# A change to a kernel

A Trainium2 kernel in raw Bass. Each change is traced through the code before it is run; then its result is given, and at the end why.

## The inputs

From the reference program:

~~~python
D_MODEL = 1024
BATCH = 1
SEQ = 256
DEPTH = 2
DEC_BATCH = 8
DEC_SEQ = 4
PAST_LEN = 2048
PAGE_SIZE = 128
N_A_LAYERS = (DEPTH + 1) // 2
N_B_LAYERS = DEPTH // 2
N_VRES = max(N_B_LAYERS - 1, 0)
CHUNK = 128
A_WIDTH = 2 * D_MODEL
A_GROUPS = 8
A_GROUP_DIM = A_WIDTH // A_GROUPS
HEAD_DIM = 64
N_HEADS = D_MODEL // HEAD_DIM
LORA_W = 64
LORA_A = 64
LORA_V = 32
LORA_G = 160
D_FF = 2816
N_EXPERTS = 8
TOP_K = 2
RMS_EPS = 1e-6
LN_EPS = 1e-5
GN_EPS = 64e-5
kernel_name = "gmlp_chunk_rwkv7_hybrid_step"
~~~

The reference program's inputs, by name, type and shape:

~~~text
x_prompt: float32 [1, 256, 1024]
x_sample: float32 [8, 4, 1024]
state_shift: float32 [1, 8, 1024]
state_wkv: float32 [1, 8, 16, 64, 64]
norm_mix_g: float32 [2, 1024]
norm_ffn_g: float32 [2, 1024]
norm_out_g: float32 [1024]
a_w_in: float32 [1, 1024, 4096]
a_b_in: float32 [1, 4096]
a_ln_g: float32 [1, 2048]
a_ln_b: float32 [1, 2048]
a_w_s: float32 [1, 8, 128, 128]
a_b_s: float32 [1, 8, 128]
a_w_out: float32 [1, 2048, 1024]
b_mu: float32 [1, 6, 1024]
b_w_rkv: float32 [1, 3, 1024, 1024]
b_w0: float32 [1, 1024]
b_w1: float32 [1, 1024, 64]
b_w2: float32 [1, 64, 1024]
b_a0: float32 [1, 1024]
b_a1: float32 [1, 1024, 64]
b_a2: float32 [1, 64, 1024]
b_v0: float32 [0, 1024]
b_v1: float32 [0, 1024, 32]
b_v2: float32 [0, 32, 1024]
b_g1: float32 [1, 1024, 160]
b_g2: float32 [1, 160, 1024]
b_k_k: float32 [1, 1024]
b_k_a: float32 [1, 1024]
b_r_k: float32 [1, 16, 64]
b_lnx_g: float32 [1, 1024]
b_lnx_b: float32 [1, 1024]
b_w_out: float32 [1, 1024, 1024]
f_w_gate: float32 [1, 1024, 2816]
f_w_up: float32 [1, 1024, 2816]
f_w_down: float32 [1, 2816, 1024]
m_router: float32 [1, 1024, 8]
m_w_gate: float32 [1, 8, 1024, 2816]
m_w_up: float32 [1, 8, 1024, 2816]
m_w_down: float32 [1, 8, 2816, 1024]
~~~

## The kernel

This version passes the check below. Parts that the changes do not touch are left out, as marked.

~~~python
from contextlib import ExitStack
import concourse.bass as bass
from concourse import mybir
ALU = mybir.AluOpType
ACT = mybir.ActivationFunctionType
AX_X = mybir.AxisListType.X
F32 = mybir.dt.float32
F32R = mybir.dt.float32r
I32 = mybir.dt.int32
U32 = mybir.dt.uint32
P = 128
D, DC = 1024, 8
NP_, NB, NS = 256, 8, 4
SMP = NB * NS
T = NP_ + SMP
TILES = ((0, 128), (128, 128), (256, 32))
AW, AC = 2048, 16
G = 8
FF, FC = 2816, 22
H, HD = 16, 64
LW, LG = 64, 160
E_, CAP = 8, 96
# ... lines 23 to 27 left out
RING = 4
MRING = 8
ARENA = 49328
FRING = 3
HRING = 3
EPIECES = 33
ALL = E_ * EPIECES
def trunk_kernel(nc, a, out):
    with ExitStack() as ctx:
        def sb(name, shape, dt=F32):
            return ctx.enter_context(nc.sbuf_tensor(name, shape, dt))
        def sem(name):
            return ctx.enter_context(nc.semaphore(name))
        banks = [ctx.enter_context(nc.psum_tensor(f"bank{i}", [P, 512], F32)) for i in range(8)]
        xT = sb("xT", [P, DC, T])
# ... lines 43 to 45 left out
        ident = sb("ident", [P, P])
        ones = sb("ones", [P, P])
        halves = sb("halves", [P, P])
        eps = sb("eps", [P, 3])
        rt = sb("rt", [P, T])
        rinv = sb("rinv", [P, T])
        with nc.sbuf_tensor("arena", [P, ARENA], F32) as arena:
# ... lines 53 to 60 left out
            sgF = sbf("sgF", [P, 4, T], F32)
            hfF = sbf("hfF", [P, 4, T], F32)
# ... lines 63 to 81 stand in the diff
        def tokens(off, chunks=DC):
            return view(off, chunks * T, "p (c t) -> p c t", c=chunks)
        def slot(i, pattern, parts=P, n=SLOT, off=0, **kw):
            return view(i * SLOT + off, n, pattern, parts=parts, **kw)
        B = [RING * SLOT + DC * T * k for k in range(10)]
# ... lines 87 to 96 left out
        def vcol(name, c):
            return vec[:, col[name] + c:col[name] + c + 1]
# ... lines 99 to 116 left out
        QR = view(B[4], 2 * DC * T, "p (c r t) -> p c r t", c=DC, r=2)
# ... lines 118 to 159 left out
        h3T = tokens(B[8])
        def eview(off, n, pattern=None, parts=P, **kw):
            return view(off, n, pattern, parts=parts, mem=emem, **kw)
        tri = eview(0, P)
        slots_i = eview(128, CAP)
        exp_i = eview(224, E_)
        rbase = 256
        def rt3(k, dt=F32):
            v_ = eview(rbase + 32 * k, 27, "p (i e) -> p i e", i=3)
            return v_ if dt is F32 else v_.bitcast(dt)
        logit, top, topi, topf = rt3(0), rt3(1), rt3(2, U32), rt3(3)
# ... lines 171 to 176 stand in the diff
            v_tr v_evac v_aggr v_std v_rstd v_norm mix_ready mix_add mix_done ao_ready ffg_ready ffu_ready
            sg_ready hf_ready fd_ready masks memz last_cols last_tr last_rows shift_out xx_ready mx_ready
            lo1_ready lo1_done lo2_ready lo2_done kvr_ready kvr_done kk_raw kk_sq kn_ready kn_root kk_chain
# ... lines 180 to 191 stand in the diff
        w_in = a["a_w_in"][0].rearrange("(k p) n -> p k n", p=P)
# ... lines 193 to 226 left out
        for q in range(4):
            piece([(lambda s: slot(s, "p (k n) -> p k n", k=DC), w[:, :, 256 * q:256 * q + 256])],
                  "wo_ready", 2 * q + 2)
        sums, arrival = [0] * RING, []
# ... lines 231 to 236 stand in the diff
        def f_used(n):
            return ("ffu_ready" if n % 2 else "ffg_ready", n - n % 2 + 2) if n < 22 else ("fd_ready", n - 21)
        def norm_pe(k, sq):
            for c in range(DC):
                nc.tensor.wait_ge(S["sq_ready"], DC * k + c + 1)
                mm = nc.tensor.matmul(banks[6][:, 0:T], ones[:, :], sq[:, c, :],
                                      start=(c == 0), stop=(c == DC - 1))
            mm.then_inc(S["norm_sum"], 1)
        def norm_act(k, sq):
# ... lines 246 to 249 left out
            nc.scalar.activation(rt[:, :], banks[6][:, 0:T], ACT.Sqrt, bias=eps[:, 0:1],
                                 scale=1.0 / D).then_inc(S["rms_ready"], 1)
# ... lines 252 to 290 left out
        def expert_load(sp, rd, g):
            e, i = g // EPIECES, g % EPIECES
            if i < 20:
                w = a["m_w_up" if i % 4 >= 2 else "m_w_gate"][0, e].rearrange("(k p) n -> p k n", p=P)
                src = w[:, 4 * (i % 2):4 * (i % 2) + 4, 512 * (i // 4):512 * (i // 4) + 512]
                dst = ering[:, g % MRING, :].rearrange("p (k n) -> p k n", k=4)
            elif i < 22:
                w = a["m_w_up" if i == 21 else "m_w_gate"][0, e].rearrange("(k p) n -> p k n", p=P)
                src = w[:, :, 2560:FF]
                dst = ering[:, g % MRING, :].rearrange("p (k n) -> p k n", k=DC)
            else:
                src = a["m_w_down"][0].rearrange("e (r p k) n -> (e r) p (k n)", k=2, p=P)[e * 11 + (i - 22)]
# ... lines 303 to 309 stand in the diff
        def q_wait(eng, what, p, nth=0):
            for name, order in (("q_pe", Q_PE), ("q_act", Q_ACT), ("q_dve", Q_DVE)):
# ... lines 312 to 315 left out
        HID_AT = (6, 10, 14, 18, 21, 23)
# ... lines 317 to 323 stand in the diff
            return slice(64 * h2, 64 * h2 + 64)
        def bc(ap, axis, shape):
            return ap.unsqueeze(axis).to_broadcast(shape)
        block = ctx.enter_context(nc.Block())
        @block.sync
        def _(sp):
            sp.dma_start(xtok[:, 0, :], a["x_prompt"][0, 0:128, :]).then_inc(S["x_in"], 16)
            sp.dma_start(xtok[:, 1, :], a["x_prompt"][0, 128:256, :]).then_inc(S["x_in"], 16)
            sp.dma_start(xtok[0:SMP, 2, :], a["x_sample"].rearrange("b t d -> (b t) d")).then_inc(S["x_in"], 16)
            def stream(lo, hi):
                for n in range(lo, hi):
                    if n >= RING:
                        _, name, value = pieces[n - RING]
# ... lines 337 to 347 left out
            for st in steps:
# ... lines 349 to 358 left out
                if st[0] == "q_out":
                    p = st[1]
                    q_wait(sp, "q_oc", p, 1)
# ... lines 362 to 364 left out
            sp.wait_ge(S["st_row"], 2)
            for h2 in range(2):
                sp.dma_start(out["wkv_prompt"][0, 0].rearrange("(c h) i j -> h i c j", h=2)[h2],
                             wkvo[64 * h2:64 * h2 + 64, :, 64 * h2:64 * h2 + 64]).then_inc(S["st_out"], 16)
# ... lines 369 to 392 stand in the diff
            count = [0]
            def step(ins):
                count[0] += 1
                ins.then_inc(S["pool_order"], 1)
                pool.wait_ge(S["pool_order"], count[0])
            step(g.memset(ident[:, :], 0.0))
            g.affine_select(out=ident[:, :], in_=ident[:, :], compare_op=ALU.not_equal, fill=1.0, base=0,
                            pattern=[[-1, P]], channel_multiplier=1).then_inc(S["const"], 1)
            g.memset(ones[:, :], 1.0).then_inc(S["const"], 1)
# ... lines 402 to 409 left out
            g.affine_select(out=wsT, in_=wsT, compare_op=ALU.is_ge, fill=0.0, base=0,
                            pattern=[[0, G], [1, P]], channel_multiplier=-1).then_inc(S["ws_masked"], 1)
# ... lines 412 to 475 left out
            step(g.affine_select(out=tri, in_=tri, compare_op=ALU.is_gt, fill=0.0, base=0,
                                 pattern=[[1, P]], channel_multiplier=-1))
            g.iota(slots_i, pattern=[[1, CAP]], base=0, channel_multiplier=0,
                   allow_small_or_imprecise_dtypes=True).then_inc(S["r_const"], 1)
            g.iota(exp_i, pattern=[[1, E_]], base=0, channel_multiplier=0,
# ... lines 481 to 486 stand in the diff
            for name, n in VEC_ROWS:
                src = a[name]
                flat = {"b_mu": lambda: src.rearrange("a i (c p) -> (a i c) p", p=P),
# ... lines 490 to 501 left out
            for b in range(NB):
                t0 = NP_ + NS * b
# ... lines 504 to 666 left out
            for c in range(DC):
                act.wait_ge(S["gn_yc"], c + 1)
                s_.activation(rkT[:, c, :], yT[:, c, :], ACT.Square).then_inc(S["gn_sq"], 1)
            act.wait_ge(S["st_out"], 32)
            for c in range(DC):
                act.wait_ge(S["gn_var"], c + 1)
                s_.activation(t1T[:, c, :], banks[4 + c % 2][:, 0:T], ACT.Sqrt, bias=eps[:, 2:3], scale=1.0 / HD) \
# ... lines 674 to 708 stand in the diff
                        e_result(rd, e - 1)
                    if i in SILU_AT:
                        q = SILU_AT.index(i)
                        act.wait_ge(S["e_piece"], rd * ALL + g)
                        if not main(rd) or 6 * e + q:
                            act.wait_ge(S["e_he"], rd * 6 * E_ + (6 * e + q))
                        w = 512 if q < 5 else 256
                        s_.activation(sgE[:, 0:w], banks[0][0:CAP, 0:w], ACT.Silu).then_inc(S["e_sg"], 1)
                    if i in HID_AT:
                        q = HID_AT.index(i)
                        nb = 4 if q < 5 else 2
# ... lines 720 to 751 stand in the diff
            dve.wait_ge(S["tr_ready"], 1)
            v.tensor_copy(vec[:, 0:VEC_N], banks[7][:, 0:VEC_N]).then_inc(S["vec_ready"], 1)
            for c in range(DC):
                dve.wait_ge(S["tr_ready"], c + 2)
                v.tensor_copy(xT[:, c, :], banks[c % 2][:, 0:T]).then_inc(S["xt_ready"], 1)
            for hf in range(2):
                dve.wait_ge(S["ws_tr"], hf + 1)
# ... lines 759 to 888 left out
            v.tensor_tensor(QR[:, :, 0, :], QR[:, :, 0, :], dT, ALU.mult).then_inc(S["scaled"], 1)
            dve.wait_ge(S["exp_ready"], 3)
            v.tensor_tensor(aT, aT, t1T, ALU.mult).then_inc(S["scaled"], 1)
# ... lines 892 to 899 left out
            v.tensor_tensor(kT, kT, t1T, ALU.mult).then_inc(S["scaled"], 1)
# ... lines 901 to 903 left out
            v.tensor_tensor(QR[:, :, 1, :], QR[:, :, 1, :], kkT, ALU.mult).then_inc(S["scaled"], 1)
# ... lines 905 to 961 left out
                    v.tensor_copy(XXq[:, :, 1, :], bc(ident[0:SMP, 0:SMP], 1, [SMP, 2, SMP])).then_inc(S["q_dve"], 1)
# ... lines 963 to 988 left out
            for c in range(DC):
# ... lines 990 to 997 left out
                dve.wait_ge(S["r_chain"], 3 * c + 3)
                dve.wait_ge(S["g_ready"], c + 1)
                v.tensor_tensor(yT[:, c, :], banks[6 + c % 2][:, 0:T], yT[:, c, :], ALU.mult).then_inc(S["yg_ready"], 1)
            for c in range(DC):
                dve.wait_ge(S["wo_ready"], c + 1)
                v.tensor_tensor(xT[:, c, :], banks[c % 4][:, 0:T], xT[:, c, :], ALU.add).then_inc(S["xt_ready"], 1)
            norm_dve(3, col["norm_ffn_g"] + 8, tokens(B[8]))
            chain = [3 * DC]
            def link(ins):
# ... lines 1007 to 1013 stand in the diff
                link(v.max(out=top[0:n, i, 0:8], in_=logit[0:n, i, 0:8]))
                v.tensor_tensor(wts[0:n, i, 0:1], top[0:n, i, 1:2], top[0:n, i, 0:1], ALU.subtract).then_inc(S["r_e"], 1)
                link(v.max_index(out=topi[0:n, i, 0:8], in_max=top[0:n, i, 0:8], in_values=logit[0:n, i, 0:8]))
                link(v.tensor_copy(topf[0:n, i, 0:2], topi[0:n, i, 0:2]))
# ... lines 1018 to 1078 stand in the diff
                        e_result(rd, e - 1)
                    if i in MULT_AT:
                        q = MULT_AT.index(i)
                        w = 512 if q < 5 else 256
                        dve.wait_ge(S["e_piece"], rd * ALL + g)
                        dve.wait_ge(S["e_sg"], rd * 6 * E_ + (6 * e + q + 1))
                        if not main(rd) or 6 * e + q >= 2:
                            dve.wait_ge(S["e_htr"], rd * 6 * E_ + (6 * e + q - 1))
                        v.tensor_tensor(hS[:, q % 2, 0:w], banks[1][0:CAP, 0:w], sgE[:, 0:w], ALU.mult) \
                            .then_inc(S["e_he"], 1)
                    if i in HID_AT:
                        q = HID_AT.index(i)
                        nb = 4 if q < 5 else 2
                        dve.wait_ge(S["e_hh"], rd * 6 * E_ + (6 * e + q + 1))
# ... lines 1093 to 1127 stand in the diff
            pe.wait_ge(S["const"], 7)
# ... lines 1129 to 1545 left out
            pe.wait_ge(S["h_ready"], 4 * DC)
            pe.wait_ge(S["router_in"], 16)
            for i, (t0, n) in enumerate(TILES):
# ... lines 1549 to 1551 left out
                mm.then_inc(S["r_logit"], 1)
            for n in range(6):
# ... lines 1554 to 1565 stand in the diff
                    nj = TILES[j][1]
                    lhs = tri[0:n, 0:n] if j == i else ones[0:nj, 0:n]
# ... lines 1568 to 1570 left out
            for j in range(3):
                nj = TILES[j][1]
# ... lines 1573 to 1620 stand in the diff
                    pe.wait_ge(S["e_hl"], rd * 6 * E_ + (6 * e + q - 1))
                for j in range(4 if q < 5 else 2):
                    o = 256 * (j // 2)
                    mm = t.transpose(banks[6 + q % 2][:, CAP * j:CAP * j + CAP], hS[:, q % 2, o + j % 2:o + 256:2],
# ... lines 1625 to 1642 stand in the diff
                        b, w = ((i % 4) // 2, 512) if i < 20 else (i - 20, 256)
                        w2 = [x[:, g % HRING, :].rearrange("p (k n) -> p k n", k=kn) for x in (wH, wL)]
                        for k in range(kn):
                            kk = kn * half + k
                            mm = product(banks[b][0:CAP, 0:w], [x[:, kk, o:o + CAP] for x in (xgH, xgL)],
                                         [x[:, k, :] for x in w2], kk == 0, kk == DC - 1)
                    else:
                        r = i - 22
                        pe.wait_ge(S["e_hl"], rd * 6 * E_ + (6 * e + r // 2 + 1))
                        w2 = [x[:, g % HRING, :].rearrange("p (k n) -> p k n", k=2) for x in (wH, wL)]
                        for k in range(2):
                            for hf in range(2):
                                mm = product(banks[4 + hf][0:CAP, :], [x[:, 2 * r + k, :] for x in (hH, hL)],
                                             [x[:, k, 512 * hf:512 * hf + 512] for x in w2],
                                             i == 22 and k == 0, i == 32 and k == 1)
# ... lines 1658 to 1691 stand in the diff
    import numpy as np
# ... lines 1693 to 1706 left out
~~~

## The check

Each version is built for the chip and then run in the instruction-level simulator with its race detector on. The run must end, and the outputs must be finite and agree with the reference within bounds. A version can fail by a data race, a semaphore race, a deadlock, NaN or inf, wrong values, a read of memory that it has not written, or a refusal by the build. The simulator fills memory that was never written with NaN and refuses most reads of bytes that still belong to an earlier tile.

## Change 1, to the kernel above

~~~diff
--- before.py
+++ after.py
@@ -63,19 +63,23 @@
         ering = sb("ering", [P, MRING, SLOT])
         wH = sb("wH", [P, HRING, SLOT], F32R)
         wL = sb("wL", [P, HRING, SLOT], F32R)
+        with nc.sbuf_tensor("hrow", [P, 4, D], F32) as hrow:
+            hrow = hrow[:, 1:4, :]
+        hH, hL = [sb(name, [P, FC, CAP], F32R) for name in ("hH", "hL")]
+        with nc.sbuf_tensor("ytk", [P, 3, 2, D], F32) as ytk:
+            pass
+        xrow = sb("xrow", [P, 2, D])[0:CAP]
         xgH, xgL = [sb(name, [P, DC, 2 * CAP], F32R) for name in ("xgH", "xgL")]
-        hH, hL = [sb(name, [P, FC, CAP], F32R) for name in ("hH", "hL")]
-        htH = sb("htH", [P, 3, D], F32R)
-        yH = sb("yH", [P, D], F32R)[0:CAP]
+        ytk_rest = sb("ytk_rest", [P, D])
+        emem = sb("emem", [P, 1024])
+        xtk = sb("xtk", [P, 3, D])
+        yS = sb("yS", [P, D])
         sgE = sb("sgE", [P, 512])[0:CAP]
-        emem = sb("emem", [P, 1024])
-        htL = sb("htL", [P, 3, D], F32R)
-        yL = sb("yL", [P, D], F32R)[0:CAP]
-        Sx = sb("Sx", [P, 3, 2 * CAP], F32R)
-        GT = sb("GT", [P, T], F32R)[0:CAP]
+        outg = sb("outg", [P, D])
         hS = sb("hS", [P, 2, 512])[0:CAP]
-        gS = sb("gS", [P, 4])[0:CAP]
-        ytok = ering[:, 0:2, :].rearrange("p a n -> p (a n)")[:, 0:3 * D].rearrange("p (i n) -> p i n", i=3)
+        Sx = sb("Sx", [P, 3, 2 * CAP])
+        Dh = nc.dram_tensor("token_rows", (T, D), F32, kind="Internal").ap()
+        Dy = nc.dram_tensor("expert_rows", (E_ * CAP + 1, D), F32, kind="Internal").ap()
         def view(off, n, pattern=None, parts=P, mem=None, **kw):
             v = (arena if mem is None else mem)[0:parts, off:off + n]
             return v.rearrange(pattern, **kw) if pattern else v
@@ -171,6 +175,13 @@
         oh1, gate, chosen, place, wts = rt3(4), rt3(5), rt3(6), rt3(7), rt3(8)
         most = eview(rbase + 300, 2)
         most_i = eview(rbase + 302, 1).bitcast(I32)
+        tokid = eview(rbase + 304, 3)
+        pk = eview(rbase + 308, 6, "p (i k) -> p i k", i=3)
+        pk1, pk2, pk3 = [eview(rbase + 316 + 8 * k, 6, "p (i k) -> p i k", i=3) for k in range(3)]
+        ci = eview(rbase + 340, 6, "p (i k) -> p i k", i=3).bitcast(I32)
+        ixi = eview(rbase + 348, E_).bitcast(I32)
+        ost = eview(rbase + 356, 9, "p (k i) -> p k i", k=3)
+        psel = eview(rbase + 368, 48, "p (i k e) -> p i k e", i=3, k=2)
         S = {}
         for name in """const pool_order vec_in x_in ws_in wsS_in router_in vec_ready tr_ready xt_ready sq_ready
             norm_sum rms_ready rinv_ready h_ready f_hi f_lo f_xh f_xl ws_tr ws_copied ws_masked z_ready gelu_done
@@ -180,12 +191,11 @@
             rk_ready rb_ready bon_ready scan_ready pc_ready tk_tr tk_act tk_dve sc_ready ms_ready xt0_ready
             xt_tr x0_ready t1_ready t1_done x_ready x_done w1_ready w1_done u_ready u_done s_ready s_scaled
             s_done y_ready y_done st_tr st_row st_out nat_in q_vx q_ux q_out gn_mean gn_yc gn_sq gn_var
-            gn_root g_ready yg_ready wo_ready r_const r_logit r_chain r_exp r_e r_sel r_pos r_most r_gate
-            h_tr h_act h_dve e_sx e_xg e_xga e_xgd e_piece e_hi e_lo e_sg e_he e_htr e_hh e_hl e_gtr e_gv e_ya e_yd
-            e_sc e_xt o_iota chunkv_out y_out q_pe q_act q_dve exp_ready scaled rows_in""".split():
+            gn_root g_ready yg_ready wo_ready r_const zero_out outg_in r_logit r_chain r_exp r_e r_sel r_pos r_most xtk_dve
+            h_tr h_act h_dve e_sx e_ix e_it e_rows e_xtr e_xga e_xgd e_piece e_hi e_lo e_sg e_he e_htr e_hh e_hl e_ya e_yd
+            e_yout hrow_out c_chain c_idx c_in c_add o_next o_std chunkv_out y_out q_pe q_act q_dve exp_ready scaled rows_in""".split():
             S[name] = sem(name)
-        landed = [sem(f"landed{i}") for i in range(RING)]
-        eland = [sem(f"expert_landed{i}") for i in range(MRING)]
+        landed = [sem(f"landed{i}") for i in range(MRING)]
         pieces = []
         def piece(loads, sem_name, value):
             pieces.append((loads, sem_name, value))
@@ -231,6 +241,7 @@
         for n, (loads, _, _) in enumerate(pieces):
             sums[n % RING] += 16 * len(loads)
             arrival.append(sums[n % RING])
+        dense = sums + [0] * (MRING - RING)
         F_GU, FPIECES = 24, 38
         def f_words(n):
             return SLOT if n < 22 else 11 * P
@@ -303,7 +314,7 @@
                 dst = ering[:, g % MRING, :]
             if not main(rd) or g >= MRING:
                 sp.wait_ge(S["e_lo"], rd * ALL + (g - MRING + 1))
-            sp.dma_start(dst, src).then_inc(eland[g % MRING], 16)
+            sp.dma_start(dst, src).then_inc(landed[g % MRING], 16)
         Q_PE = ("q_score", "q_score", "q_s0t", "q_xtr", "q_qs", "q_t1", "q_xt2", "q_w1r", "q_u", "q_y", "q_st", "q_otr")
         Q_ACT = ("q_s0", "q_s0", "q_x", "q_w1t", "q_t1c", "q_w1", "q_uc", "q_yc", "q_oc", "q_oc")
         Q_DVE = ("q_ms", "q_ms", "q_xt0", "q_xt0", "q_xt2c", "q_stm", "q_stm", "q_send")
@@ -317,7 +328,6 @@
         TRANSPOSE_AT = (5, 9, 13, 17, 20, 22)
         GATE_AT = (0, 4, 8, 12, 16, 20)
         UP_AT = (2, 6, 10, 14, 18, 21)
-        XB = (2, 3, 6, 7)
         def main(rd):
             return isinstance(rd, int)
         def hrows(h2):
@@ -369,24 +379,34 @@
             stream(len(pieces) - 1, len(pieces))
             sp.wait_ge(S["wo_ready"], DC)
             sp.wait_ge(S["yg_ready"], DC)
-            for g in range(ALL):
-                expert_load(sp, 0, g)
+            def y_store(rd, e):
+                sp.wait_ge(S["e_ya"], rd * E_ + (e + 1))
+                sp.wait_ge(S["e_yd"], rd * E_ + (e + 1))
+                sp.dma_start(Dy[CAP * e:CAP * e + CAP, :], yS[0:CAP, :]).then_inc(S["e_yout"], 16)
+            def e_round(rd):
+                for g in range(ALL):
+                    if g > EPIECES and g % EPIECES == 12:
+                        y_store(rd, g // EPIECES - 1)
+                    expert_load(sp, rd, g)
+                y_store(rd, E_ - 1)
+            for i, (t0, n) in enumerate(TILES):
+                sp.wait_ge(S["h_act"], i + 1)
+                sp.wait_ge(S["h_dve"], i + 1)
+                sp.dma_start(Dh[t0:t0 + n, :], hrow[0:n, i, :]).then_inc(S["hrow_out"], 16)
+            e_round(0)
             sp.wait_ge(S["r_most"], 2)
             with sp.If(sp.value_load(most_i[0:1, 0:1], min_val=0, max_val=T) > CAP):
                 with sp.Fori(0, 2) as ps:
-                    for g in range(ALL):
-                        expert_load(sp, ps + 1, g)
-            for n in range(6):
-                sp.wait_ge(S["h_act" if n % 2 == 0 else "h_dve"], 6 + n // 2 + 1)
-                i, q = n // 2, n % 2
+                    e_round(ps + 1)
+            for i, (t0, n) in enumerate(TILES):
+                sp.wait_ge(S["h_dve"], 3 + i + 1)
                 dst = out["y_sample"].rearrange("b t d -> (b t) d") if i == 2 else out["y_prompt"][0, P * i:P * i + P, :]
-                sp.dma_start(dst[:, 512 * q:512 * q + 512], ytok[0:TILES[i][1], i, 512 * q:512 * q + 512]) \
-                    .then_inc(S["y_out"], 16)
+                sp.dma_start(dst, ytk[0:n, i, 0, :]).then_inc(S["y_out"], 16)
             sp.wait_ge(S["chunkv_out"], 16)
             sp.wait_ge(S["shift_out"], 32)
             sp.wait_ge(S["q_out"], 16 * 2 * DC)
             sp.wait_ge(S["st_out"], 32)
-            sp.wait_ge(S["y_out"], 16 * 6)
+            sp.wait_ge(S["y_out"], 16 * 3)
         @block.gpsimd
         def _(pool):
             g = nc.gpsimd
@@ -481,6 +501,39 @@
                    allow_small_or_imprecise_dtypes=True).then_inc(S["r_const"], 1)
             g.memset(chosen, 0.0).then_inc(S["r_const"], 1)
             g.memset(place, 0.0).then_inc(S["r_const"], 1)
+            for i in range(3):
+                g.iota(tokid[:, i:i + 1], pattern=[[0, 1]], base=P * i, channel_multiplier=1,
+                       allow_small_or_imprecise_dtypes=True).then_inc(S["r_const"], 1)
+            g.memset(pk, 0.0).then_inc(S["r_const"], 1)
+            g.memset(topf, 0.0).then_inc(S["r_const"], 1)
+            step(g.memset(yS[0:1, :], 0.0))
+            pool.dma_start(Dy[E_ * CAP:E_ * CAP + 1, :], yS[0:1, :]).then_inc(S["zero_out"], 16)
+            pool.dma_start(outg[:, :], a["norm_out_g"].rearrange("(o n) -> o n", o=1).to_broadcast([P, D])) \
+                .then_inc(S["outg_in"], 16)
+            pool.wait_ge(S["zero_out"], 16)
+            pool.wait_ge(S["hrow_out"], 48)
+            def e_round(rd):
+                for e in range(E_):
+                    pool.wait_ge(S["e_it"], rd * E_ + (e + 1))
+                    if not main(rd) or e >= 2:
+                        pool.wait_ge(S["e_xtr"], rd * 2 * E_ + 2 * (e - 1))
+                    g.indirect_dma_start(out=xrow[:, e % 2, :], out_offset=None, in_=Dh[:, :],
+                                         in_offset=bass.IndirectOffsetOnAxis(ap=ixi[0:CAP, e:e + 1], axis=0)) \
+                        .then_inc(S["e_rows"], 16)
+                pool.wait_ge(S["c_idx"], rd + 1)
+                pool.wait_ge(S["e_yout"], rd * 16 * E_ + 16 * E_)
+                pool.wait_ge(S["e_piece"], rd * ALL + ALL)
+                for i, (_, n) in enumerate(TILES):
+                    for k in range(2):
+                        g.indirect_dma_start(out=ytk[0:n, i, k, :], out_offset=None, in_=Dy[:, :],
+                                             in_offset=bass.IndirectOffsetOnAxis(ap=ci[0:n, i, k:k + 1], axis=0)) \
+                            .then_inc(S["c_in"], 16)
+            e_round(0)
+            pool.wait_ge(S["r_most"], 2)
+            with pool.If(pool.value_load(most_i[0:1, 0:1], min_val=0, max_val=T) > CAP):
+                with pool.Fori(0, 2) as ps:
+                    pool.wait_ge(S["c_add"], ps * 6 + 6)
+                    e_round(ps + 1)
         @block.scalar
         def _(act):
             at = 0
@@ -674,35 +727,41 @@
                     .then_inc(S["gn_root"], 1)
             act.wait_ge(S["q_out"], 16 * 2 * DC)
             norm_act(3, tokens(B[9]))
-            for n in range(6):
+            for n in range(0, 6, 2):
                 act.wait_ge(S["h_tr"], n + 1)
                 i, q = n // 2, n % 2
                 rows = TILES[i][1]
-                s_.activation(htH[0:rows, i, 512 * q:512 * q + 512], banks[2 + n % 4][0:rows, :], ACT.Copy) \
+                s_.activation(hrow[0:rows, i, 512 * q:512 * q + 512], banks[2 + n % 4][0:rows, :], ACT.Copy) \
                     .then_inc(S["h_act"], 1)
             act.wait_ge(S["r_e"], 3)
             for i, (_, n) in enumerate(TILES):
                 s_.activation(wts[0:n, i, 1:2], wts[0:n, i, 0:1], ACT.Exp).then_inc(S["r_exp"], 1)
             def e_w_high(rd, g):
-                act.wait_ge(eland[g % MRING], rd * (16 * ALL // MRING) + 16 * (g // MRING + 1))
+                act.wait_ge(landed[g % MRING], dense[g % MRING] + rd * (16 * ALL // MRING) + 16 * (g // MRING + 1))
                 if not (main(rd) and g < HRING):
                     act.wait_ge(S["e_piece"], rd * ALL + (g - HRING + 1))
                 s_.activation(wH[:, g % HRING, :], ering[:, g % MRING, :], ACT.Copy).then_inc(S["e_hi"], 1)
-            def e_x_high(rd, pair):
-                for j in range(4):
-                    act.wait_ge(S["e_xg"], rd * 16 + (4 * pair + j + 1))
-                    s_.activation(xgH[:, 2 * j:2 * j + 2, :], banks[XB[j]][:, 0:4 * CAP].rearrange("p (c s) -> p c s", c=2),
+            def e_x_high(rd, e):
+                for j in range(2):
+                    act.wait_ge(S["e_xtr"], rd * 2 * E_ + (2 * e + j + 1))
+                    s_.activation(xgH[:, 4 * j:4 * j + 4, CAP * (e % 2):CAP * (e % 2) + CAP],
+                                  banks[2 + j][:, 0:4 * CAP].rearrange("p (c s) -> p c s", c=4),
                                   ACT.Copy).then_inc(S["e_xga"], 1)
             def e_result(rd, e):
                 act.wait_ge(S["e_piece"], rd * ALL + (e + 1) * EPIECES)
-                act.wait_ge(S["e_gv"], rd * E_ + (e + 1))
-                for hf in range(2):
-                    s_.activation(yH[:, 512 * hf:512 * hf + 512], banks[4 + hf][0:CAP, :], ACT.Copy,
-                                  scale=gS[:, 0:1]).then_inc(S["e_ya"], 1)
+                if not main(rd) or e:
+                    act.wait_ge(S["e_yout"], rd * 16 * E_ + 16 * e)
+                s_.activation(yS[0:CAP, 0:512], banks[4][0:CAP, :], ACT.Copy).then_inc(S["e_ya"], 1)
+            for n in range(0, 6, 2):
+                act.wait_ge(S["h_tr"], 6 + n + 1)
+                i, q = n // 2, n % 2
+                rows = TILES[i][1]
+                s_.activation(xtk[0:rows, i, 512 * q:512 * q + 512], banks[4 + n % 4][0:rows, :], ACT.Copy) \
+                    .then_inc(S["h_act"], 1)
             def e_round(rd):
                 e_w_high(rd, 0)
+                e_w_high(rd, 1)
                 e_x_high(rd, 0)
-                e_w_high(rd, 1)
                 for g in range(ALL):
                     e, i = g // EPIECES, g % EPIECES
                     if i == 0 and e:
@@ -720,32 +779,24 @@
                         act.wait_ge(S["e_htr"], rd * 6 * E_ + (6 * e + q + 1))
                         s_.activation(hH[:, 4 * q:4 * q + nb, :], banks[6 + q % 2][:, 0:nb * CAP]
                                       .rearrange("p (j s) -> p j s", j=nb), ACT.Copy).then_inc(S["e_hh"], 1)
-                    if i == 15:
-                        act.wait_ge(S["e_gtr"], rd * E_ + (e + 1))
-                        s_.activation(GT, banks[2][0:CAP, 0:T], ACT.Copy)
-                        s_.activation(gS[:, 0:1], banks[3][0:CAP, 0:1], ACT.Copy).then_inc(S["e_gv"], 1)
-                    if i == 27 and e % 2 and e < E_ - 1:
-                        e_x_high(rd, e // 2 + 1)
+                    if i == 27 and e < E_ - 1:
+                        e_x_high(rd, e + 1)
                     if g + 2 < ALL:
                         e_w_high(rd, g + 2)
                 e_result(rd, E_ - 1)
             e_round(0)
             with act.If(act.value_load(most_i[0:1, 0:1], min_val=0, max_val=T) > CAP):
                 with act.Fori(0, 2) as ps:
+                    act.wait_ge(S["c_add"], ps * 6 + 6)
                     e_round(ps + 1)
-                act.wait_ge(S["e_xt"], DC * 3 * E_)
-            sq = tokens(B[9])
-            for c in range(DC):
-                act.wait_ge(S["e_xt"], DC * (E_ - 1) + c + 1)
-                s_.activation(sq[:, c, :], xT[:, c, :], ACT.Square).then_inc(S["sq_ready"], 1)
-            act.wait_ge(S["norm_sum"], 5)
-            s_.activation(rt[:, :], banks[0][:, 0:T], ACT.Sqrt, bias=eps[:, 0:1], scale=1.0 / D).then_inc(S["rms_ready"], 1)
-            for n in range(0, 6, 2):
-                act.wait_ge(S["h_tr"], 6 + n + 1)
-                i, q = n // 2, n % 2
-                rows = TILES[i][1]
-                s_.activation(ytok[0:rows, i, 512 * q:512 * q + 512], banks[2 + n % 4][0:rows, :], ACT.Copy) \
-                    .then_inc(S["h_act"], 1)
+                act.wait_ge(S["c_add"], 18)
+            for i, (_, n) in enumerate(TILES):
+                act.wait_ge(S["c_add"], 2 * i + 2)
+                s_.activation(ytk[0:n, i, 1, :], xtk[0:n, i, :], ACT.Square, accum_out=ost[0:n, 0, i:i + 1]) \
+                    .then_inc(S["o_std"], 1)
+                act.wait_ge(S["o_std"], 2 * i + 1)
+                s_.activation(ost[0:n, 1, i:i + 1], ost[0:n, 0, i:i + 1], ACT.Sqrt, bias=eps[0:n, 0:1], scale=1.0 / D) \
+                    .then_inc(S["o_std"], 1)
         @block.vector
         def _(dve):
             v = nc.vector
@@ -1007,7 +1058,7 @@
                 chain[0] += 1
                 ins.then_inc(S["r_chain"], 1)
                 dve.wait_ge(S["r_chain"], chain[0])
-            dve.wait_ge(S["r_const"], 4)
+            dve.wait_ge(S["r_const"], 9)
             for i, (_, n) in enumerate(TILES):
                 dve.wait_ge(S["r_logit"], 3)
                 link(v.tensor_copy(logit[0:n, i, 0:8], banks[i // 2][0:n, 8 * i:8 * i + 8]))
@@ -1018,61 +1069,87 @@
                 link(v.tensor_scalar(oh1[0:n, i, 0:8], exp_i[0:n, :], topf[0:n, i, 0:1], None, ALU.is_equal))
                 v.scalar_tensor_tensor(out=chosen[0:n, i, 0:8], in0=exp_i[0:n, :], scalar=topf[0:n, i, 1:2],
                                        in1=oh1[0:n, i, 0:8], op0=ALU.is_equal, op1=ALU.add).then_inc(S["r_sel"], 1)
-            for n in range(6):
-                dve.wait_ge(S["h_act"], n + 1)
+            for n in range(1, 6, 2):
+                dve.wait_ge(S["h_tr"], n + 1)
                 i, q = n // 2, n % 2
                 rows = TILES[i][1]
-                v.tensor_tensor(htL[0:rows, i, 512 * q:512 * q + 512], banks[2 + n % 4][0:rows, :],
-                                htH[0:rows, i, 512 * q:512 * q + 512].bitcast(F32), ALU.subtract).then_inc(S["h_dve"], 1)
+                v.tensor_copy(hrow[0:rows, i, 512 * q:512 * q + 512], banks[2 + n % 4][0:rows, :]).then_inc(S["h_dve"], 1)
             dve.wait_ge(S["r_pos"], 1)
             for i, (_, n) in enumerate(TILES):
                 link(v.tensor_copy(place[0:n, i, 0:8], banks[1][0:n, 32 + 8 * i:40 + 8 * i]))
+            def e_slots(rd, e):
+                if not main(rd) or e >= 2:
+                    dve.wait_ge(S["e_ix"], rd * E_ + (e - 1))
+                o = CAP * (e % 2)
+                for i, (_, n) in enumerate(TILES):
+                    v.tensor_scalar(Sx[0:n, i, o:o + CAP], slots_i[0:n, :], place[0:n, i, e:e + 1],
+                                    chosen[0:n, i, e:e + 1], ALU.is_equal, ALU.mult).then_inc(S["e_sx"], 1)
+            def e_index(rd, e):
+                dve.wait_ge(S["e_ix"], rd * E_ + (e + 1))
+                v.tensor_copy(ixi[0:CAP, e:e + 1], banks[3][0:CAP, 500:501]).then_inc(S["e_it"], 1)
+            e_slots(0, 0)
             v.reduce_max(most[:, 0:1], banks[1][:, 64:72], AX_X).then_inc(S["r_most"], 1)
+            e_index(0, 0)
             dve.wait_ge(S["r_most"], 1)
             v.tensor_copy(most_i, most[:, 0:1]).then_inc(S["r_most"], 1)
-            def e_slots(rd, pair):
-                if not main(rd) or pair:
-                    dve.wait_ge(S["e_gtr"], rd * E_ + 2 * pair)
-                for i, (_, n) in enumerate(TILES):
-                    for j in range(2):
-                        e = 2 * pair + j
-                        v.tensor_scalar(Sx[0:n, i, CAP * j:CAP * j + CAP], slots_i[0:n, :], place[0:n, i, e:e + 1],
-                                        chosen[0:n, i, e:e + 1], ALU.is_equal, ALU.mult).then_inc(S["e_sx"], 1)
             def e_w_low(rd, g):
                 dve.wait_ge(S["e_hi"], rd * ALL + (g + 1))
                 v.tensor_tensor(wL[:, g % HRING, :], ering[:, g % MRING, :], wH[:, g % HRING, :].bitcast(F32),
                                 ALU.subtract).then_inc(S["e_lo"], 1)
-            def e_x_low(rd, pair):
-                for j in range(4):
-                    dve.wait_ge(S["e_xga"], rd * 16 + (4 * pair + j + 1))
-                    v.tensor_tensor(xgL[:, 2 * j:2 * j + 2, :],
-                                    banks[XB[j]][:, 0:4 * CAP].rearrange("p (c s) -> p c s", c=2),
-                                    xgH[:, 2 * j:2 * j + 2, :].bitcast(F32), ALU.subtract).then_inc(S["e_xgd"], 1)
+            def e_x_low(rd, e):
+                for j in range(2):
+                    dve.wait_ge(S["e_xga"], rd * 2 * E_ + (2 * e + j + 1))
+                    o = CAP * (e % 2)
+                    v.tensor_tensor(xgL[:, 4 * j:4 * j + 4, o:o + CAP],
+                                    banks[2 + j][:, 0:4 * CAP].rearrange("p (c s) -> p c s", c=4),
+                                    xgH[:, 4 * j:4 * j + 4, o:o + CAP].bitcast(F32), ALU.subtract).then_inc(S["e_xgd"], 1)
             def e_result(rd, e):
-                dve.wait_ge(S["e_gv"], rd * E_ + (e + 1))
-                for hf in range(2):
-                    dve.wait_ge(S["e_ya"], rd * 2 * E_ + (2 * e + hf + 1))
-                    v.scalar_tensor_tensor(out=yL[:, 512 * hf:512 * hf + 512], in0=banks[4 + hf][0:CAP, :],
-                                           scalar=gS[:, 0:1], in1=yH[:, 512 * hf:512 * hf + 512].bitcast(F32),
-                                           op0=ALU.mult, op1=ALU.subtract).then_inc(S["e_yd"], 1)
-            def e_add(rd, e, c):
-                dve.wait_ge(S["e_sc"], rd * DC * E_ + (e * DC + c + 1))
-                v.tensor_tensor(xT[:, c, :], banks[2 + c % 2][:, 0:T], xT[:, c, :], ALU.add).then_inc(S["e_xt"], 1)
+                dve.wait_ge(S["e_piece"], rd * ALL + (e + 1) * EPIECES)
+                if not main(rd) or e:
+                    dve.wait_ge(S["e_yout"], rd * 16 * E_ + 16 * e)
+                v.tensor_copy(yS[0:CAP, 512:1024], banks[5][0:CAP, :]).then_inc(S["e_yd"], 1)
+            def c_index(rd):
+                v.tensor_scalar(pk1, pk, 0.0, None, ALU.is_ge).then_inc(S["c_chain"], 1)
+                dve.wait_ge(S["c_chain"], rd * 4 + 1)
+                v.scalar_tensor_tensor(out=pk2, in0=pk, scalar=float(CAP), in1=pk1, op0=ALU.is_lt, op1=ALU.mult) \
+                    .then_inc(S["c_chain"], 1)
+                v.scalar_tensor_tensor(out=pk3, in0=topf[:, :, 0:2], scalar=float(CAP), in1=pk, op0=ALU.mult,
+                                       op1=ALU.add).then_inc(S["c_chain"], 1)
+                dve.wait_ge(S["c_chain"], rd * 4 + 3)
+                v.scalar_tensor_tensor(out=pk1, in0=pk3, scalar=float(-E_ * CAP), in1=pk2, op0=ALU.add, op1=ALU.mult) \
+                    .then_inc(S["c_chain"], 1)
+                dve.wait_ge(S["c_chain"], rd * 4 + 4)
+                v.tensor_scalar(ci, pk1, float(E_ * CAP), None, ALU.add).then_inc(S["c_idx"], 1)
+            def combine(rd):
+                for i, (_, n) in enumerate(TILES):
+                    for k in range(2):
+                        dve.wait_ge(S["c_in"], rd * 96 + 96)
+                        if k:
+                            dve.wait_ge(S["c_add"], rd * 6 + (2 * i + 1))
+                        v.scalar_tensor_tensor(out=xtk[0:n, i, :], in0=ytk[0:n, i, k, :], scalar=wts[0:n, i, 3 + k:4 + k],
+                                               in1=xtk[0:n, i, :], op0=ALU.mult, op1=ALU.add).then_inc(S["c_add"], 1)
             for i, (_, n) in enumerate(TILES):
                 dve.wait_ge(S["r_exp"], 3)
                 link(v.tensor_scalar(wts[0:n, i, 2:3], wts[0:n, i, 1:2], 1.0, None, ALU.add))
                 link(v.reciprocal(wts[0:n, i, 3:4], wts[0:n, i, 2:3]))
                 link(v.tensor_tensor(wts[0:n, i, 4:5], wts[0:n, i, 1:2], wts[0:n, i, 3:4], ALU.mult))
-                link(v.tensor_scalar(oh1[0:n, i, 0:8], oh1[0:n, i, 0:8], wts[0:n, i, 3:4], None, ALU.mult))
-                link(v.tensor_scalar(gate[0:n, i, 0:8], exp_i[0:n, :], topf[0:n, i, 1:2], wts[0:n, i, 4:5],
-                                     ALU.is_equal, ALU.mult))
-                v.tensor_tensor(gate[0:n, i, 0:8], gate[0:n, i, 0:8], oh1[0:n, i, 0:8], ALU.add).then_inc(S["r_gate"], 1)
-            dve.wait_ge(S["r_gate"], 3)
+                for k in range(2):
+                    link(v.scalar_tensor_tensor(out=psel[0:n, i, k, :], in0=exp_i[0:n, :], scalar=topf[0:n, i, k:k + 1],
+                                                in1=place[0:n, i, 0:8], op0=ALU.is_equal, op1=ALU.mult,
+                                                accum_out=pk[0:n, i, k:k + 1]))
+            for n in range(1, 6, 2):
+                dve.wait_ge(S["h_tr"], 6 + n + 1)
+                i, q = n // 2, n % 2
+                rows = TILES[i][1]
+                v.tensor_copy(xtk[0:rows, i, 512 * q:512 * q + 512], banks[4 + n % 4][0:rows, :]).then_inc(S["xtk_dve"], 1)
             def e_round(rd):
-                e_slots(rd, 0)
+                if not main(rd):
+                    e_slots(rd, 0)
+                    e_index(rd, 0)
                 e_w_low(rd, 0)
+                e_w_low(rd, 1)
                 e_x_low(rd, 0)
-                e_w_low(rd, 1)
+                c_index(rd)
                 for g in range(ALL):
                     e, i = g // EPIECES, g % EPIECES
                     if i == 0 and e:
@@ -1093,35 +1170,31 @@
                         v.tensor_tensor(hL[:, 4 * q:4 * q + nb, :], banks[6 + q % 2][:, 0:nb * CAP]
                                         .rearrange("p (j s) -> p j s", j=nb), hH[:, 4 * q:4 * q + nb, :].bitcast(F32),
                                         ALU.subtract).then_inc(S["e_hl"], 1)
-                    if e and 5 <= i < 13:
-                        e_add(rd, e - 1, i - 5)
-                    if i == 22 and e % 2 and e < E_ - 1:
-                        e_slots(rd, e // 2 + 1)
-                    if i == 27 and e % 2 and e < E_ - 1:
-                        e_x_low(rd, e // 2 + 1)
+                    if i == 5 and e < E_ - 1:
+                        e_slots(rd, e + 1)
+                    if i == 9 and e < E_ - 1:
+                        e_index(rd, e + 1)
+                    if i == 27 and e < E_ - 1:
+                        e_x_low(rd, e + 1)
                     if g + 2 < ALL:
                         e_w_low(rd, g + 2)
                 e_result(rd, E_ - 1)
-                for c in range(DC):
-                    e_add(rd, E_ - 1, c)
+                combine(rd)
             e_round(0)
             with dve.If(dve.value_load(most_i[0:1, 0:1], min_val=0, max_val=T) > CAP):
                 with dve.Fori(0, 2) as ps:
-                    dve.wait_ge(S["e_gtr"], ps * E_ + E_)
-                    v.tensor_scalar(slots_i, slots_i, float(CAP), None, ALU.add).then_inc(S["o_iota"], 1)
-                    dve.wait_ge(S["o_iota"], ps + 1)
+                    dve.wait_ge(S["c_add"], ps * 6 + 6)
+                    dve.wait_ge(S["c_in"], ps * 96 + 96)
+                    v.tensor_scalar(place, place, float(-CAP), None, ALU.add).then_inc(S["o_next"], 1)
+                    v.tensor_scalar(pk, pk, float(-CAP), None, ALU.add).then_inc(S["o_next"], 1)
+                    dve.wait_ge(S["o_next"], 2 * ps + 2)
                     e_round(ps + 1)
-            v.wait_ge(S["rms_ready"], 5)
-            v.reciprocal(rinv[:, :], rt[:, :]).then_inc(S["rinv_ready"], 1)
-            v.wait_ge(S["rinv_ready"], 5)
-            for c in range(DC):
-                v.scalar_tensor_tensor(out=h3T[:, c, :], in0=xT[:, c, :], scalar=vcol("norm_out_g", c), in1=rinv[:, :],
-                                       op0=ALU.mult, op1=ALU.mult).then_inc(S["h_ready"], 1)
-            for n in range(1, 6, 2):
-                dve.wait_ge(S["h_tr"], 6 + n + 1)
-                i, q = n // 2, n % 2
-                rows = TILES[i][1]
-                v.tensor_copy(ytok[0:rows, i, 512 * q:512 * q + 512], banks[2 + n % 4][0:rows, :]).then_inc(S["h_dve"], 1)
+            dve.wait_ge(S["outg_in"], 16)
+            for i, (_, n) in enumerate(TILES):
+                dve.wait_ge(S["o_std"], 2 * i + 2)
+                link(v.reciprocal(ost[0:n, 2, i:i + 1], ost[0:n, 1, i:i + 1]))
+                v.scalar_tensor_tensor(out=ytk[0:n, i, 0, :], in0=xtk[0:n, i, :], scalar=ost[0:n, 2, i:i + 1],
+                                       in1=outg[0:n, :], op0=ALU.mult, op1=ALU.mult).then_inc(S["h_dve"], 1)
         @block.tensor
         def _(pe):
             t = nc.tensor
@@ -1554,12 +1627,12 @@
                 i, q = n // 2, n % 2
                 t0, rows = TILES[i]
                 if n >= 4:
-                    pe.wait_ge(S["h_dve"], n - 3)
+                    pe.wait_ge(S["h_act" if n % 2 == 0 else "h_dve"], 1)
                 for j in range(4):
                     mm = t.transpose(banks[2 + n % 4][0:rows, P * j:P * j + P], h3T[:, 4 * q + j, t0:t0 + rows], ident[:, :])
                 mm.then_inc(S["h_tr"], 1)
             pe.wait_ge(S["r_sel"], 3)
-            pe.wait_ge(S["r_const"], 4)
+            pe.wait_ge(S["r_const"], 9)
             first = True
             for i, (_, n) in enumerate(TILES):
                 for j in range(i + 1):
@@ -1573,48 +1646,36 @@
                 mm = t.matmul(banks[1][:, 64:72], ones[0:nj, :], chosen[0:nj, j, 0:8], start=False, stop=(j == 2),
                               skip_group_check=True)
             mm.then_inc(S["r_pos"], 1)
-            pe.wait_ge(S["h_act"], 6)
-            pe.wait_ge(S["h_dve"], 6)
-            pe.wait_ge(S["r_most"], 2)
-            def e_gather(rd, pair):
-                pe.wait_ge(S["e_sx"], rd * 6 * (E_ // 2) + 6 * (pair + 1))
-                if pair:
-                    pe.wait_ge(S["e_hl"], rd * 6 * E_ + 6 * 2 * pair)
-                    pe.wait_ge(S["e_gv"], rd * E_ + 2 * pair)
+            pe.wait_ge(S["h_act"], 3)
+            pe.wait_ge(S["h_dve"], 3)
+            def e_index(rd, e):
+                pe.wait_ge(S["e_sx"], rd * 3 * E_ + 3 * (e + 1))
+                o = CAP * (e % 2)
+                for i, (_, rows) in enumerate(TILES):
+                    mm = t.matmul(banks[3][0:CAP, 500:501], Sx[0:rows, i, o:o + CAP], tokid[0:rows, i:i + 1],
+                                  start=(i == 0), stop=(i == 2))
+                mm.then_inc(S["e_ix"], 1)
+            e_index(0, 0)
+            for n in range(6):
+                i, q = n // 2, n % 2
+                t0, rows = TILES[i]
+                if n >= 4:
+                    pe.wait_ge(S["h_act"] if n % 2 == 0 else S["xtk_dve"], 4 if n % 2 == 0 else 1)
                 for j in range(4):
-                    for k in range(2):
-                        c = 2 * j + k
-                        for i, (_, rows) in enumerate(TILES):
-                            for m, ht in enumerate((htH, htL)):
-                                mm = t.matmul(banks[XB[j]][:, 2 * CAP * k:2 * CAP * k + 2 * CAP],
-                                              ht[0:rows, i, P * c:P * c + P], Sx[0:rows, i, :],
-                                              start=(k == 0 and i == 0 and m == 0), stop=(i == 2 and m == 1),
-                                              skip_group_check=True)
-                    mm.then_inc(S["e_xg"], 1)
+                    mm = t.transpose(banks[4 + n % 4][0:rows, P * j:P * j + P], xT[:, 4 * q + j, t0:t0 + rows], ident[:, :])
+                mm.then_inc(S["h_tr"], 1)
+            def e_tokens(rd, e):
+                pe.wait_ge(S["e_rows"], rd * 16 * E_ + 16 * (e + 1))
+                for c in range(DC):
+                    mm = t.transpose(banks[2 + c // 4][:, CAP * (c % 4):CAP * (c % 4) + CAP],
+                                     xrow[:, e % 2, P * c:P * c + P], ident[0:CAP, 0:CAP])
+                    if c % 4 == 3:
+                        mm.then_inc(S["e_xtr"], 1)
             def product(dst, lhs, rhs, start, stop):
                 for m, (l, r) in enumerate(((0, 0), (0, 1), (1, 0))):
                     mm = t.matmul(dst, lhs[l], rhs[r], start=(start and m == 0), stop=(stop and m == 2),
                                   skip_group_check=True)
                 return mm
-            def e_gates(rd, e):
-                if not main(rd) or e:
-                    pe.wait_ge(S["e_xt"], rd * DC * E_ + e * DC)
-                o = CAP * (e % 2)
-                for i, (t0, rows) in enumerate(TILES):
-                    t.transpose(banks[2][0:CAP, t0:t0 + rows], Sx[0:rows, i, o:o + CAP].bitcast(F32), ident[0:rows, 0:rows])
-                for i, (t0, rows) in enumerate(TILES):
-                    mm = t.matmul(banks[3][0:CAP, 0:1], Sx[0:rows, i, o:o + CAP].bitcast(F32), gate[0:rows, i, e:e + 1],
-                                  start=(i == 0), stop=(i == 2))
-                mm.then_inc(S["e_gtr"], 1)
-            def e_scatter(rd, e, c):
-                if c == 0:
-                    pe.wait_ge(S["e_yd"], rd * 2 * E_ + 2 * (e + 1))
-                    pe.wait_ge(S["e_gv"], rd * E_ + (e + 1))
-                if c >= 2:
-                    pe.wait_ge(S["e_xt"], rd * DC * E_ + (e * DC + c - 1))
-                t.matmul(banks[2 + c % 2][:, 0:T], yH[:, P * c:P * c + P], GT, start=True, stop=False)
-                t.matmul(banks[2 + c % 2][:, 0:T], yL[:, P * c:P * c + P], GT, start=False, stop=True) \
-                    .then_inc(S["e_sc"], 1)
             def e_hidden(rd, e, q):
                 pe.wait_ge(S["e_he"], rd * 6 * E_ + (6 * e + q + 1))
                 if not main(rd) or 6 * e + q >= 2:
@@ -1625,18 +1686,21 @@
                                      ident[0:CAP, 0:CAP])
                 mm.then_inc(S["e_htr"], 1)
             def e_round(rd):
-                e_gather(rd, 0)
+                if not main(rd):
+                    e_index(rd, 0)
+                e_tokens(rd, 0)
                 for g in range(ALL):
                     e, i = g // EPIECES, g % EPIECES
                     o = CAP * (e % 2)
-                    if i == 0 and e % 2 == 0:
-                        pe.wait_ge(S["e_xgd"], rd * 16 + 4 * (e // 2 + 1))
+                    if i == 0:
+                        pe.wait_ge(S["e_xgd"], rd * 2 * E_ + 2 * (e + 1))
                     if i in GATE_AT and (not main(rd) or e or i):
                         pe.wait_ge(S["e_sg"], rd * 6 * E_ + (6 * e + GATE_AT.index(i)))
                     if i in UP_AT and (not main(rd) or e or i > 2):
                         pe.wait_ge(S["e_he"], rd * 6 * E_ + (6 * e + UP_AT.index(i)))
                     if i == 22 and (not main(rd) or e):
-                        pe.wait_ge(S["e_yd"], rd * 2 * E_ + 2 * e)
+                        pe.wait_ge(S["e_ya"], rd * E_ + e)
+                        pe.wait_ge(S["e_yd"], rd * E_ + e)
                     pe.wait_ge(S["e_lo"], rd * ALL + (g + 1))
                     if i < 22:
                         kn, half = (4, i % 2) if i < 20 else (DC, 0)
@@ -1658,34 +1722,17 @@
                     mm.then_inc(S["e_piece"], 1)
                     if i in TRANSPOSE_AT:
                         e_hidden(rd, e, TRANSPOSE_AT.index(i))
-                    if e and 3 <= i < 11:
-                        e_scatter(rd, e - 1, i - 3)
-                    if i == 13:
-                        e_gates(rd, e)
-                    if i == 24 and e % 2 and e < E_ - 1:
-                        e_gather(rd, e // 2 + 1)
-                for c in range(DC):
-                    e_scatter(rd, E_ - 1, c)
+                    if i == 6 and e < E_ - 1:
+                        e_index(rd, e + 1)
+                    if i == 25 and e < E_ - 1:
+                        e_tokens(rd, e + 1)
+            pe.wait_ge(S["h_act"], 6)
+            pe.wait_ge(S["xtk_dve"], 3)
+            pe.wait_ge(S["r_most"], 2)
             e_round(0)
             with pe.If(pe.value_load(most_i[0:1, 0:1], min_val=0, max_val=T) > CAP):
                 with pe.Fori(0, 2) as ps:
-                    pe.wait_ge(S["e_xt"], ps * DC * E_ + DC * E_)
                     e_round(ps + 1)
-                pe.wait_ge(S["e_xt"], DC * 3 * E_)
-            sq = tokens(B[9])
-            for c in range(DC):
-                pe.wait_ge(S["sq_ready"], DC * 4 + c + 1)
-                mm = t.matmul(banks[0][:, 0:T], ones[:, :], sq[:, c, :], start=(c == 0), stop=(c == DC - 1))
-            mm.then_inc(S["norm_sum"], 1)
-            pe.wait_ge(S["h_ready"], 5 * DC)
-            for n in range(6):
-                i, q = n // 2, n % 2
-                t0, rows = TILES[i]
-                if n >= 4:
-                    pe.wait_ge(S["h_act" if n % 2 == 0 else "h_dve"], 6 + (n - 4) // 2 + 1)
-                for j in range(4):
-                    mm = t.transpose(banks[2 + n % 4][0:rows, P * j:P * j + P], h3T[:, 4 * q + j, t0:t0 + rows], ident[:, :])
-                mm.then_inc(S["h_tr"], 1)
 OUTS = {"y_prompt": (1, NP_, D), "y_sample": (NB, NS, D), "chunk_v": (1, NB, NS, AW), "shift_prompt": (1, 1, D),
         "wkv_prompt": (1, 1, H, HD, HD), "shift_sample": (1, NB, D), "wkv_sample": (1, NB, H, HD, HD)}
 def kernel(**inputs):
~~~

### Trace

1. The diff in order.
 - Memory list: `hrow` (freed) lies under `hH,hL`, and `ytk` (freed) under `xrow,xgH,xgL,ytk_rest`. `emem` moves; `xtk`, `yS`, `outg`, and DRAM `Dh`, `Dy` are new.
 - `emem`: adds `tokid`, `pk`..`pk3`, `ci`, `ixi`, `ost`, `psel`.
 - Semaphores: 7 names go, 15 come; `eland` merges into `landed[0..7]` with base `dense`.
 - SP: stores `hrow`, stores `yS` per expert, final stores from `ytk`.
 - Pool: new constants, zero row, `outg`, gathers.
 - ACT, DVE: half copies, one-expert `xgH/xgL`, `yS`, indices, combine, final norm.
 - PE: index matmul in bank 3 column 500, `xT` transposes in banks 4-7, row transposes in banks 2-3; gates and scatter go.

2. Overlays in words. SLOT is 2048, from 4*512. `ering` 16384, `wH` and `wL` 6144 each: 28672 past `ering`'s start. `hrow` is 4096 words and `hH,hL` are 2*2112 = 4224, so `hrow` fits under them. `ytk` is 6144; `xrow` 2048 + `xgH` 1536 + `xgL` 1536 + `ytk_rest` 1024 = 6144, an exact cover. `emem` at 39040 is clear of `ytk`. The list ends at 47296 (47588 before), so space does not grow. If `ering` begins where the arena does, `h3T` at B[8] = 26624 ends at 28928; `hrow[:, 1:4]` starts at 29696 and misses it.

3. Semaphore count. The name string is printed whole: 146 new names plus 8 `landed` = 154, against 150 before. The Trainium skill's overview gives 256 per core. No refusal follows from that number.

4. Can merged `landed` confuse waits? `dense = sums + [0]*4` is taken after the sums are final. Expert loads start after `wo_ready` DC, so the dense pieces are consumed. Slot 0, g=8: SP waits `e_lo` 1, ACT waits dense+32. Each slot has one load in flight. Rounds add 16*264/8 = 528, matching `16 * ALL // MRING`.

5. `h3` rows. PE transposes n=0..5 use banks 2,3,4,5,2,3. n=4 waits `h_act` 1 (n=0 copied) and n=5 waits `h_dve` 1 (n=1 copied). SP for tile i waits both at i+1: the right halves. Pool waits `hrow_out` 48, all three transfers at their full 16. Does `hH` overwrite `hrow` too soon? Its first write needs `e_htr`, hence `e_piece`, `e_xgd`, `e_xtr`, `e_rows`, and so that pool wait. Closed.

6. Constants. `r_const`: 4 old + 3 `tokid` + `pk` + `topf` = 9, the value DVE and PE await. `pk` and `topf` are zeroed on all partitions, so `c_index` reading tile 2 beyond row 32 finds written bytes. In `emem`: `most_i` 558, `tokid` 560-562, `pk` 564-569, `pk1..3` 572-593, `ci` 596-601, `ixi` 604-611, `ost` 612-620, `psel` 624-671. None overlap.

7. Index path. `e_slots(0,0)` gives `e_sx` 3; PE has `h_act` 3 and `h_dve` 3, so bank 3 is evacuated, and gives `e_ix` 1. DVE reads column 500 and gives `e_it` 1. Later, at i=6 of expert e, the `start` on bank 3 follows the `e_xgd` wait at i=0, so token columns 0-383 are already read. `e_tokens(e+1)` at i=25 waits `e_rows`, behind `e_it`, so DVE has finished reading bank 3. ACT and DVE alternate: DVE takes bank 2 after `e_xga`, then bank 3 after the second. No same-bank pair is left unordered.

8. Does `e_rows` count mixed transfers? Gather e+1 needs `e_it` e+2, which needs the PE index matmul at i=6 of e, after PE passed `e_rows` for e. One in flight. `xrow` reuse: e=2 waits `e_xtr` 2, e=7 waits 12, rd=1 e=0 waits 14; each names the previous user of that half.

9. Cycle search. DVE i=5 produces slots, PE i=6 consumes them, DVE i=9 waits the index, pool gathers, PE i=25 transposes, ACT and DVE i=27 copy. By i=9 DVE has lowered pieces through 10, enough for PE to reach 6; by i=27 through 28, enough for 25. SP stores expert e-1 at load 33e+12, needing results from i=0 of e; loads through 33e+11 are already issued. ACT result e waits `e_yout` 16e, from a store issued one expert earlier. No cycle in the printed order.

10. `yS` and `Dy`. The zero row uses `yS[0:1]`; pool waits `zero_out` before any gather, so ACT's first `yS` write follows. SP stores at g=45..243 (experts 0-6), then 7: `e_yout` 128, as pool waits. Dy rows 0-767 and 768 are all written. PE at i=22 waits `e_ya` and `e_yd` before reusing banks 4-5.

11. `xT` rows. Banks 4,5,6,7,4,5; n=4 waits `h_act` 4 and n=5 `xtk_dve` 1. PE then waits `h_act` 6, `xtk_dve` 3, `r_most` 2, so bank 1 has been read before expert writes, and `combine` inherits both halves of `xtk` through `e_piece`.

12. Arithmetic. Slot s of expert x gives (96x+s-768)*valid+768: row 96x+s, or zero row 768. Weights columns 3 and 4 belong to top 1 and 2. `c_chain` waits 1, 3, 4 cover `pk1`, then `pk2/pk3`, then rewritten `pk1`. Empty slots gather row 0, finite, and no `ci` names their result. Overflow subtracts 96 from `place` and `pk` twice: 3*96 = 288 = T.

13. Does `ytk` trample live operands? Pool first waits `e_piece` ALL, so PE is done with `xrow`, `xgH`, `xgL`. In overflow rounds pool, ACT and DVE all wait `c_add` 6*ps+6 before refilling. `c_in` 96 is six transfers of 16. SP's next `Dy` stores follow ACT's `c_add` wait. Closed.

14. Final norm. ACT waits `c_add` 2i+2 (18 under the branch), squares `xtk` into the spent `ytk[...,1,:]`, and takes the root after `o_std` 2i+1. DVE waits 2i+2 and `outg_in`. SP waits `h_dve` 4..6. Removed `sq_ready`, `norm_sum`, `rinv_ready` passes have no waits left behind.

15. Early pool writes to `emem` at its new address, `yS` and `outg` depend on earlier arena users in omitted lines 412-475 and the omitted views. This cannot be settled from the page. The same holds for the builder's treatment of `accum_out` on `scalar_tensor_tensor`.

16. No printed line yields a fault. The riskiest new access is the gather into `ytk` over `xrow/xgH/xgL`, closed by `pool.wait_ge(S["e_piece"], rd * ALL + ALL)`. The remaining risk is mainly a race from the early pool writes into reused arena bytes. The forecast is a pass.

Verdict before the run: it passes the check (chance of passing: 75 in 100).

### Result

The version passed the check.

## Why change 1 passed

A near version failed with a data race:

~~~text
RaceCondition: Single-core race (core 0)
WRITE(hrow) without proper synchronization with prior op READ(arena) which is PE instruction #3922, but this WRITE is only synchronized with PE instructions through #3918.
Prior Instruction I-14974 :  PE Matmult out=[dt.float32@bank3_set+384:[[512, 128], [1, 128]]] in=[dt.float32@ident_set:[[128, 128], [1, 128]], dt.float32@arena_set+28640:[[49328, 128], [1, 128]]] start_tensor_calc=True stop_tensor_calc=True is_transpose=True tile_size=(128, 128) tile_position=(0, 0)  update:S[h_tr]++1
[cut]
~~~

From that version to this one:

~~~diff
--- before.py
+++ after.py
@@ -64,6 +64,6 @@
         wH = sb("wH", [P, HRING, SLOT], F32R)
         wL = sb("wL", [P, HRING, SLOT], F32R)
-        with nc.sbuf_tensor("hrow", [P, 3, D], F32) as hrow:
-            pass
+        with nc.sbuf_tensor("hrow", [P, 4, D], F32) as hrow:
+            hrow = hrow[:, 1:4, :]
         hH, hL = [sb(name, [P, FC, CAP], F32R) for name in ("hH", "hL")]
         with nc.sbuf_tensor("ytk", [P, 3, 2, D], F32) as ytk:
~~~

The easiest place to break was the overlay of `hrow` on older arena bytes. `h3T = tokens(B[8])` covers words 26624 to 28927. If `ering` starts at arena word 0, as the printed sizes and the message suggest, `hH` begins at 28672, so the first 256 words there still belong to the last chunk of `h3T`. ACT copies n=0 into `hrow` after `h_tr` 1, while PE is still transposing n=1, which reads chunks 4 to 7.

`hrow = hrow[:, 1:4, :]` moves the rows to 29696, beyond 28927, and ends them at 32767, inside the `hH`, `hL` span that ends at 32895.

The near version lacked that shift. Its message names a PE transpose reading `arena_set+28640` into `bank3_set+384`: 26624 + 7*288 = 28640, and 384 is j=3, so this is the last transpose of n=1. The write was ordered only through PE #3918, four instructions before #3922, which is where n=0 ends. The writer is therefore likely ACT's n=0 copy into words 28672 to 29183.

The rule comes from the message and the code: a write over reused bytes needs proper synchronization with their last read, such as a wait covering it, or other bytes. Here other bytes are used.

On a chip. No chip run of this version is shown, and a pass in the simulator leaves that open.

The trace in hindsight. The forecast was right. Step 2 decided it: it put the end of `h3T` at 28928 and the shifted rows at 29696. It did so under an "if" about where `ering` begins, since those lines are left out; the message's 28640 fits that layout. The trace did not test why the first plane is skipped, nor the overlap of `hrow` with `tokens(B[9])`, words 28928 to 31231; the `h_tr` wait covers its PE reads, because PE issues and completes those matmuls first. Step 16 named the `ytk` gather as riskiest, not this edge. The doubts of step 15, on left-out lines, are settled for the simulator by the pass.

To carry over. When a change lays a new buffer over arena bytes, compute the end of each older view there in words, and check that the first writer's wait covers that view's last read, not merely an earlier one in the same loop.
